# A change to a kernel

A Trainium2 kernel in Tile. Each change is traced through the code before it is run; then its result is given, and at the end why.

## The inputs

From the reference program:

~~~python
D_MODEL = 2048
BATCH = 1
SEQ = 256
DEPTH = 1
CHUNK = 64
Q_BLOCK = 128
ATT_HEADS = 4
ATT_HEAD_DIM = 128
ATT_V_DIM = 2 * ATT_HEAD_DIM
ATT_WIDTH = ATT_HEADS * ATT_V_DIM
ROPE_THETA = 10000.0
CONV_CH = D_MODEL - ATT_WIDTH
CONV_WIDTH = 31
QK_COLS = ATT_HEADS * 2 * ATT_HEAD_DIM
IN_COLS = 2 * QK_COLS + ATT_WIDTH + 2 * CONV_CH
MIX_WIDTH = ATT_WIDTH + CONV_CH
FFN_HIDDEN = int(math.ceil(8 * D_MODEL / 3 / 256) * 256)
EPS = 1e-6
LN_EPS = 1e-5
kernel_name = "hybrid_diffattn_conformerconv_block"
_drawn_inputs = setup_inputs
def setup_inputs(seed: int = 0) -> dict:
    key = jax.random.key(seed)
    ks = jax.random.split(key, 20)
    f32 = jnp.float32
    L = DEPTH
    d = ATT_HEAD_DIM
    nrm = lambda k, shape, s: jax.random.normal(k, shape, f32) * s
    return {
        "x": jax.random.normal(ks[0], (BATCH, SEQ, D_MODEL), f32),
        "norm1_g": 1.0 + nrm(ks[1], (L, D_MODEL), 0.02),
        "w_in": nrm(ks[2], (L, D_MODEL, IN_COLS), D_MODEL ** -0.5),
        "q_norm_g": 1.0 + nrm(ks[3], (L, d), 0.02),
        "k_norm_g": 1.0 + nrm(ks[4], (L, d), 0.02),
        "lambda_q1": nrm(ks[5], (L, d), 0.1),
        "lambda_k1": nrm(ks[6], (L, d), 0.1),
        "lambda_q2": nrm(ks[7], (L, d), 0.1),
        "lambda_k2": nrm(ks[8], (L, d), 0.1),
        "subln_g": 1.0 + nrm(ks[9], (L, ATT_V_DIM), 0.02),
        "conv_w": nrm(ks[10], (L, CONV_WIDTH, 1, CONV_CH), CONV_WIDTH ** -0.5),
        "conv_b": nrm(ks[11], (L, CONV_CH), 0.02),
        "conv_ln_g": 1.0 + nrm(ks[12], (L, CONV_CH), 0.02),
        "conv_ln_b": nrm(ks[13], (L, CONV_CH), 0.02),
        "w_out": nrm(ks[14], (L, MIX_WIDTH, D_MODEL), MIX_WIDTH ** -0.5),
        "norm2_g": 1.0 + nrm(ks[15], (L, D_MODEL), 0.02),
        "w_gate": nrm(ks[16], (L, D_MODEL, FFN_HIDDEN), D_MODEL ** -0.5),
        "w_up": nrm(ks[17], (L, D_MODEL, FFN_HIDDEN), D_MODEL ** -0.5),
        "w_down": nrm(ks[18], (L, FFN_HIDDEN, D_MODEL), FFN_HIDDEN ** -0.5),
    }
def setup_inputs(seed=0):
    import zlib
    import numpy as np
    out = dict(_drawn_inputs(seed))
    spreads = {}
    factors = {'norm1_g': 2.857,
     'q_norm_g': 5.88,
     'k_norm_g': 5.66,
     'lambda_k2': 3.823,
     'subln_g': 5.333,
     'conv_b': 3.369,
     'conv_ln_g': 6.362,
     'conv_ln_b': 7.004,
     'norm2_g': 4.373}
    for name, (base, spread) in spreads.items():
        noise = np.random.default_rng([zlib.crc32(name.encode()), seed]).standard_normal(out[name].shape)
        drawn = base * np.exp(spread * noise) if base else spread * noise
        out[name] = __import__('jax').numpy.asarray(drawn.astype(out[name].dtype))
    for name, factor in factors.items():
        out[name] = (out[name] * factor).astype(out[name].dtype)
    return out
~~~

## The kernel

This version passes the check below. Parts that the changes do not touch are left out, as marked.

~~~python
import bisect
import math
from collections import deque
from contextlib import ExitStack
import numpy as np
import concourse.bass as bass
import concourse.tile as tile
from concourse import mybir
from concourse.masks import make_identity
from concourse._compat import with_exitstack
F32 = mybir.dt.float32
F32R = mybir.dt.float32r
AF = mybir.ActivationFunctionType
ALU = mybir.AluOpType
AX = mybir.AxisListType
P = 128
D = 2048
S = 256
NM = S // P
CHUNK = 64
H = 4
DH = 128
E = 2 * DH
CC = 1024
NCT = CC // P
W = 31
FF = 5632
KD = D // P
N = 512
LINE = 128
EPS = 1e-6
LN_EPS = 1e-5
LAMBDA_INIT = 0.8 - 0.6 * math.exp(0.0)
THETA = 10000.0
MASKED = -3.0e38
ROWS = (("norm1_g", "g1", KD), ("norm2_g", "g2", KD), ("subln_g", "sg", 2),
        ("conv_b", "cb", NCT), ("conv_ln_g", "lg", NCT), ("conv_ln_b", "lb", NCT))
VECS = ("q_norm_g", "k_norm_g", "lambda_q1", "lambda_k1", "lambda_q2", "lambda_k2")
NR = sum(n for _, _, n in ROWS)
AT = {key: sum(n for _, _, n in ROWS[:i]) for i, (_, key, _) in enumerate(ROWS)}
NK = 2
WARM = 17
XPARTS = (range(0, 1), range(1, 2)) + tuple(range(k, k + 2) for k in range(2, 16, 2))
CONV_BLOCKS = (2, 2, 2, 2)
H_FROM = 5
AHEAD = 2
ROUND_AHEAD, MINUS_AHEAD = 3, 5
RAW_BUFS = 4
AUX = 4
MINUS_FROM = 8
LAG = (3, 2, 6)
HL_BUFS = 4
KTILE_US = 1.30
TAP_US = 0.396
CHAIN_US = 0.127
LO_US = 0.568
FGROUPS = (4, 4, 3)
HK = KD // 2
NS = 4
REST = [k for k in range(KD) if k % HK >= NS]
TWOS = [tuple(REST[i : i + 2]) for i in range(0, len(REST), 2)]
ORDER = "sgGsgGsUUsUu"
FIRST = "gugusGsUsGsU"
Q1, Q6, Q7, Q5, Q2, Q4, Q3, QX = range(8)
PRODUCTS = ((Q6, 5, 1), (Q7, 6, 2), (Q5, 4, 3), (Q1, 0, 5), (Q2, 1, 6), (Q4, 2, 0), (Q3, 3, 4))
DOWN = (dict(pairs=((1, 0), (1, 1), (2, 0)), order=("sgGsgGgsuUuUu",) * 2),
        dict(pairs=((4, 0), (4, 1), (5, 0)), order=("sgGsgGgsuUuUu",) * 2),
        dict(pairs=((8, 0), (8, 1), (9, 0)), order=("sGsGgsUUu", "sGsGGsUUu")))
RAW_AHEAD = 5
LOAD_AHEAD, DMA_AHEAD, SUMS_AHEAD, HI_AHEAD, LO_AHEAD = 9, 5, 5, 4, 3
BLOCKS = 2 * KD + 1
TO_TRANSPOSE = 5
def rope_constants():
    inv = np.float32(THETA) ** (-np.arange(0, DH, 2, dtype=np.float32) / np.float32(DH))
    ang = np.arange(S, dtype=np.float32)[:, None] * inv[None, :].astype(np.float32)
    c, s = np.cos(ang), np.sin(ang)
    return np.ascontiguousarray(
        np.stack([np.concatenate([c, c], -1), np.concatenate([-s, s], -1)], 1).astype(np.float32)
    )
@with_exitstack
def tile_block(
    ctx: ExitStack,
    tc: tile.TileContext,
    x, xt, conv_w, vecs, rope, wts, out, placed_at,
):
    nc = tc.nc
    PSUM = bass.MemoryType.PSUM
    act, dve, pool, pe, sp = nc.scalar, nc.vector, nc.gpsimd, nc.tensor, nc.sync
    const = ctx.enter_context(tc.tile_pool(name="const", bufs=1))
    wp = ctx.enter_context(tc.tile_pool(name="wp", bufs=4))
    early = ctx.enter_context(tc.tile_pool(name="early", bufs=2))
    prestack = ExitStack()
    pre = prestack.enter_context(tc.tile_pool(name="pre", bufs=2))
    once = prestack.enter_context(tc.tile_pool(name="once", bufs=1))
    small = prestack.enter_context(tc.tile_pool(name="small", bufs=4))
    acc_ps = ctx.enter_context(tc.tile_pool(name="acc", bufs=4, space=PSUM))
    aux_ps = ctx.enter_context(tc.tile_pool(name="aux", bufs=AUX, space=PSUM))
    h = [pre.tile([P, D], F32, tag=f"h{m}", name=f"h{m}", bufs=1) for m in range(NM)]
    rstd2 = [const.tile([P, 1], F32, tag=f"rstd2_{m}", name=f"rstd2_{m}") for m in range(NM)]
    ident = const.tile([P, P], F32, tag="ident", name="ident")
    make_identity(nc, ident)
    arena = [const.tile([P, BLOCKS, P], F32R, tag=f"l{x}", name=f"l{x}") for x in ("hi", "lo")]
    neghalf = once.tile([P, 8], F32, tag="neghalf", name="neghalf")
    pool.memset(neghalf, -0.5)
    def warm_up(n):
        warm = aux_ps.tile([P, N], F32, tag="aux", name="ps_warm")
        for _ in range(n):
            pe.transpose(warm[:, :P], ident, ident)
    warm_up(WARM)
    cols = once.tile([P, NR], F32, tag="cols", name="cols")
    halves_of_x = [early.tile([P, HK, S], F32, tag="wb", name="xt") for _ in range(2)]
    def x_load(ks, queue):
        i, k = divmod(ks[0], HK)
        n = len(ks)
        queue.dma_start(out=halves_of_x[i][:, k : k + n].rearrange("p k s -> p (k s)"),
                        in_=xt[:, NR + ks[0] * S : NR + (ks[0] + n) * S])
    head = pre.tile([P, NK * N], F32, tag="lod", name="head", bufs=1)[:, : NR + S]
    act.dma_start(out=head, in_=xt[:, : NR + S])
    x_load(XPARTS[1], act)
    pool.tensor_scalar(cols, head[:, :NR], 1.0, 0.0, ALU.mult, ALU.add)
    act.copy(small.tile([P, 8], F32, tag="rsq", name="first"), neghalf)
    def col(key, k):
        return cols[:, AT[key] + k : AT[key] + k + 1]
    cw = pre.tile([P, LINE * 2], F32, tag="cw", name="cw", bufs=1)[:, : NCT * W].rearrange("p (c w) -> p c w", c=NCT)
    gcs = {}
    neg_lam = once.tile([P, 1], F32, tag="neg_lam", name="neg_lam")
    rt = pre.tile([P, NM, 2, DH], F32, tag="vb", name="rt")
    gb = pre.tile([P, 2, DH], F32, tag="att", name="gb", bufs=4)
    lamv = pre.tile([P, 4, DH], F32, tag="vc", name="lamv")
    def late_loads():
        sp.dma_start(out=cw.rearrange("p c w -> p (c w)"), in_=conv_w)
        for t, v in ((gb, vecs[:2]), (lamv, vecs[2:])):
            sp.dma_start(out=t, in_=v.rearrange("(o v) d -> o v d", o=1).to_broadcast(list(t.shape)))
        sp.dma_start(out=rt, in_=rope.rearrange("(m p) c d -> p m c d", p=P))
    def late_constants():
# ... lines 136 to 142 left out
        for i, key in enumerate("qk"):
            for m in range(NM):
                t = pre.tile([P, 2, DH], F32, tag=f"gcs{key}{m}", name=f"gcs{key}{m}", bufs=1)
# ... lines 146 to 149 left out
        lp = pre.tile([P, 2, DH], F32, tag="att", name="lp", bufs=4)
        for i in range(2):
            pool.tensor_tensor(lp[:, i, :], lamv[:, 2 * i, :], lamv[:, 2 * i + 1, :], ALU.mult)
        yield from lag(4)
        dve.tensor_reduce(ls, lp, AX.X, ALU.add)
    ls = once.tile([P, 2], F32, tag="ls", name="ls")
    def negative_lambda():
        le = once.tile([P, 2], F32, tag="le", name="le")
        act.activation(le, ls, AF.Exp)
        pool.tensor_tensor(neg_lam, le[:, 1:2], le[:, 0:1], ALU.subtract)
        pool.tensor_scalar(neg_lam, neg_lam, 1.0, -LAMBDA_INIT, ALU.mult, ALU.add)
    def rsqrt_mean(dst, ss, n, eps):
        k = dst.shape[-1]
        t = small.tile([P, 8], F32, tag="rsq", name="rsq")
        pool.tensor_scalar(t[:, :k], ss, 1.0 / n, eps, ALU.mult, ALU.add)
        pool.tensor_tensor(dst, t[:, :k], neghalf[:, :k], ALU.pow)
    slot = [0]
    halves = {}
    def lhs_pair(pfx, k):
        if k % 2 == 0:
            halves[pfx] = lhs_two(pfx, k)
        return tuple(t[:, k % 2, :] for t in halves[pfx])
    def lhs_two(pfx, k):
        at = slot[0] % (KD // 2) * 4
        slot[0] += 1
        return arena_two(at)
    def arena_two(at):
        return tuple(a[:, at : at + 4].rearrange("p (k m) c -> p k (m c)", k=2) for a in arena)
    def split_scaled(pair, src, scale):
        hi, lo = pair
        act.activation(hi, src, AF.Copy, scale=scale)
        dve.scalar_tensor_tensor(lo, src, scale, hi.bitcast(F32), ALU.mult, ALU.subtract)
    running = []
    def start(gen):
        running.append(gen)
    def resume():
        for g in list(running):
            if next(g, StopIteration) is StopIteration:
                running.remove(g)
    def lag(n):
        for _ in range(n):
            yield
    held = [0]
    def room(n, hold=0):
        while held[0] + n > AUX:
            yield
        held[0] += hold
# ... lines 197 to 199 left out
    def spend(us):
        credit[0] -= us
    def run_side():
        credit[0] = min(credit[0] + KTILE_US, KTILE_US)
        while side and credit[0] > 0:
            side_step()
    def side_step():
        two = side[:2]
        turn[0] += 1
        q = two[turn[0] % len(two)]
        spend(TAP_US if len(two) > 1 else TAP_US + CHAIN_US)
        q.popleft()()
        if not q:
            side.remove(q)
    chunks = []
    before = {}
    def block(w, cols, ks, xs, done=None, bkey=None, first=True, last=True, spare=False, cuts=()):
        ks = list(ks)
        cols = [(cols, N)] if isinstance(cols, int) else cols
# ... lines 219 to 222 left out
        while i < len(ks):
            part = ks[i : i + (cuts.pop(0) if cuts else NK * N // width)]
            i += len(part)
            chunks.append(dict(w=w, k0=part[0], nk=len(part), cols=cols, width=width, xs=xs, bkey=bkey,
                               first=part[0] == ks[0] and first, last=last and i == len(ks),
                               done=done if i == len(ks) else None, spare=spare, by_dma=False,
                               load=load_chunk, round=round_chunk,
                               split=split_chunk, multiply=multiply))
    next_weight = [0]
    def weights(parts):
        n = sum(w for _, _, _, w in parts)
        src = wts[next_weight[0] : next_weight[0] + P * n].rearrange("(p n) -> p n", n=n)
        placed_at.append((next_weight[0], n, parts))
        next_weight[0] += P * n
        return src
    def load_chunk(c):
        view = lambda t: t.rearrange("p (k n) -> p k n", n=c["width"])[:, : c["nk"]]
        c["view"] = view
        if c.get("spare_raw"):
            c["raw"] = view(early.tile([P, 4 * N], F32, tag="wb", name="raw")[:, : NK * N])
        else:
            c["raw"] = view(wp.tile([P, NK * N], F32, tag="raw", name="raw", bufs=RAW_BUFS))
        ks = c["ks"] if "ks" in c else range(c["k0"], c["k0"] + c["nk"])
        c["src"] = src = weights([(c["w"], k, col, n) for k in ks for col, n in c["cols"]])
        sp.dma_start(out=c["raw"].rearrange("p k n -> p (k n)"), in_=src)
    def minus_chunk(c):
        c["lo"] = c["view"](pre.tile([P, NK * N], F32R, tag="lod", name="lod", bufs=1))
        act.activation(c["lo"], c["raw"], AF.Copy, scale=-1.0)
        pool.dma_start(out=c["lo"].rearrange("p k n -> p (k n)"), in_=c["src"].bitcast(F32R), accum_op=ALU.add)
    def round_chunk(c):
        c["hi"] = c["view"](wp.tile([P, NK * N], F32R, tag="whi", name="whi", bufs=HL_BUFS))
        act.copy(c["hi"], c["raw"])
        if c["by_dma"]:
            c["lo"] = c["view"](wp.tile([P, NK * N], F32R, tag="wlo", name="wlo", bufs=HL_BUFS))
            act.activation(c["lo"], c["raw"], AF.Copy, scale=-1.0)
            pool.dma_start(out=c["lo"].rearrange("p k n -> p (k n)"), in_=c["src"].bitcast(F32R), accum_op=ALU.add)
    def split_chunk(c):
        if "lo" not in c:
            c["lo"] = c["view"](wp.tile([P, NK * N], F32R, tag="wlo", name="wlo", bufs=HL_BUFS))
            dve.tensor_tensor(c["lo"], c["raw"], c["hi"].bitcast(F32), ALU.subtract)
            spend(LO_US * c["nk"] * c["width"] / N)
    def operand(xs, k):
        while (pair := xs(k)) is None:
            while side:
                side_step()
            resume()
        return pair
    accs = {}
    def multiply(c):
        hi, lo = c["hi"], c["lo"]
        key = c["bkey"]
        if c["first"]:
            if c["spare"]:
# ... lines 276 to 278 left out
                accs[key] = [aux_ps.tile([P, N], F32, tag="aux", name="acc") for _ in range(NM)]
            else:
                accs[key] = [acc_ps.tile([P, N], F32, tag="acc", name="acc") for _ in range(NM)]
# ... lines 282 to 284 left out
        def first_half(m, j):
            ms = slice(m * P, (m + 1) * P)
            xhi, xlo = operand(c["xs"], c["k0"] + j)
            pe.matmul(ps[m], xhi[:, ms], hi[:, j, :], start=c["first"] and j == 0, stop=False)
            pe.matmul(ps[m], xlo[:, ms], hi[:, j, :], start=False, stop=False)
        def second_half(m, j):
            ms = slice(m * P, (m + 1) * P)
            xhi, _ = operand(c["xs"], c["k0"] + j)
            pe.matmul(ps[m], xhi[:, ms], lo[:, j, :], start=False, stop=c["last"] and j == nk - 1)
# ... lines 294 to 313 left out
    def earlier(at, i, n):
        k = bisect.bisect_left(at, i) - n
        return at[k] if k >= 0 else None
    def may_load(i):
        c = chunks[i]
        if "kind" not in c:
            return False
        if "sides" in c:
            o = earlier(pair_at, i, 2)
            return "hi" in forms and (o is None or o in parted)
        o = earlier(two_at, i, RAW_BUFS)
        return o is None or o in parted or (o in rounded and chunks[o]["by_dma"])
    def load_until(n, forced=False):
        while loaded[0] < min(n, len(chunks)):
            i = loaded[0]
            if not (forced or may_load(i)):
                return
            loaded[0] += 1
            if i in before:
                before[i]()
            chunks[i]["load"](chunks[i])
    def may_sum(i):
        o = earlier(pair_at, i, 1)
        return "sides" not in chunks[i] or (loaded[0] > i and (o is None or o in parted))
    def sums_of(i):
        c = chunks[i]
        if "sides" in c and "t" not in c:
            load_until(i + 1, True)
            o = earlier(pair_at, i, 1)
            if o is not None:
                part_of(o)
            pair_sums(c)
    def minus_of(i):
        load_until(i + 1, True)
        minus_chunk(chunks[i])
    def may_round_raw(t, i):
        c = chunks[i]
        if "sides" not in c:
            return True
        o = earlier(pair_at, i, 2)
        return loaded[0] > i and o is not None and o < t
    def round_of(i):
        if i not in rounded:
            rounded.add(i)
            load_until(i + 1, True)
            sums_of(i)
            chunks[i]["round"](chunks[i])
    def part_of(i):
        if i not in parted:
            parted.add(i)
            round_of(i)
            chunks[i]["split"](chunks[i])
    def run_chunks():
        n = len(chunks)
        pair_at.extend(i for i, c in enumerate(chunks) if "sides" in c)
        two_at.extend(i for i, c in enumerate(chunks) if "kind" in c and "sides" not in c)
        at = dict(part=0, dma=0, sums=0, round=0, minus=0, raw=0)
        first = next(i for i, c in enumerate(chunks) if "kind" in c)
        def until(what, do, stop, only=lambda c: True, may=lambda i: True):
            while at[what] < min(n, stop) and may(at[what]):
                if only(chunks[at[what]]):
                    do(at[what])
                at[what] += 1
# ... lines 377 to 399 left out
    rstd1 = [once.tile([P, 1], F32, tag=f"rstd1_{m}", name=f"rstd1_{m}") for m in range(NM)]
    ss1 = [small.tile([P, D // N], F32, tag=f"ss1_{m}", name=f"ss1_{m}", bufs=1) for m in range(NM)]
    def square_sum(src, accum, **kw):
        junk = pre.tile([P, N], F32, tag="junk", name="junk", bufs=1)
        act.activation(junk[:, : src.shape[-1]], src, AF.Square, accum_out=accum, **kw)
    def h_load(i):
        m, cs = i % NM, slice(i // NM * D // 2, (i // NM + 1) * D // 2)
        sp.dma_start(out=h[m][:, cs], in_=x[m * P : (m + 1) * P, cs])
        h_loaded.append(i)
    h_loaded = []
    def x_part(ks):
        for k in ks:
            xT[k] = lhs_pair("x", k)
            src = halves_of_x[k // HK][:, k % HK] if k else head[:, NR:]
            split_scaled(xT[k], src, col("g1", k) if k > 1 else head[:, AT["g1"] + k : AT["g1"] + k + 1])
    def x_rest():
# ... lines 416 to 425 left out
        for m in range(NM):
            ss = small.tile([P, 1], F32, tag="ss1", name="ss1")
# ... lines 428 to 432 left out
    NB = N // P
    HN = N // 2
    UP = NB * (S + W - 1)
    upad = [pre.tile([P, -(-UP // LINE) * LINE], F32, tag=f"upad{b}", name=f"upad{b}", bufs=1)[:, :UP].rearrange(
# ... lines 437 to 439 left out
    y = pre.tile([P, NCT, S], F32, tag="y", name="y", bufs=1)
    def glu_done(c0, nct, ps):
# ... lines 442 to 446 left out
        for m in range(NM):
            sig.append(pre.tile([P, HN], F32, tag="p1", name="sig"))
# ... lines 449 to 451 left out
        for m in range(NM):
            u = pre.tile([P, HN], F32, tag="wt", name="u", bufs=4)
# ... lines 454 to 458 left out
        pt = aux_ps.tile([P, 2, S], F32, tag="aux", name="ps_u")
# ... lines 460 to 469 left out
    def tap(k, ct):
        src = upad[ct // NB][:, ct % NB, k : k + S]
        wk = cw[:, ct, k : k + 1]
        dve.scalar_tensor_tensor(y[:, ct, :], src, wk, y[:, ct, :], ALU.mult, ALU.add)
        if k == W - 1:
            tapped[ct // NB] += 1
            if tapped[ct // NB] == NB:
                start(conv_back(ct // NB))
    tapped = [0, 0]
    ytok = {}
    stats = [small.tile([P, 2, dve.BN_STATS_DIM], F32, tag=f"stats{m}", name=f"stats{m}", bufs=1) for m in range(NM)]
    mixc = {}
    mixa = {}
    def conv_back(b):
# ... lines 484 to 486 left out
        for m in range(NM):
            pt = aux_ps.tile([P, N], F32, tag="aux", name="ps_y")
# ... lines 489 to 504 left out
        act.activation(small.tile([P, 8], F32, tag="rsq", name="first"), neghalf, AF.Silu)
        mv = small.tile([P, NM, 2], F32, tag="mv", name="mv", bufs=1)
        for m in range(NM):
            dve.bn_aggr(mv[:, m, :], stats[m].rearrange("p a b -> p (a b)"))
        lnr = small.tile([P, NM], F32, tag="lnr", name="lnr", bufs=1)
        rsqrt_mean(lnr, mv[:, :, 1], 1.0, LN_EPS)
        lnb = small.tile([P, NM], F32, tag="lnb", name="lnb", bufs=1)
# ... lines 512 to 519 left out
        for b in range(2):
            for t in range(NB // 2):
                yield from room(1)
                pt = aux_ps.tile([P, 2, S], F32, tag="aux", name="ps_ln")
# ... lines 524 to 527 left out
                for j in range(2):
                    ct = b * NB + 2 * t + j
                    z = pre.tile([P, N], F32, tag="va", name="z")[:, :S]
                    act.activation(z, pt[:, j, :], AF.Silu, bias=col("lb", ct), scale=col("lg", ct))
                    hi = pre.tile([P, S], F32R, tag="mchi", name=f"mchi{ct}", bufs=NCT)
                    lo = pre.tile([P, S], F32R, tag="mclo", name=f"mclo{ct}", bufs=NCT)
# ... lines 534 to 538 left out
    v_sb = [pre.tile([P, H * E], F32, tag=f"v{m}", name=f"v{m}", bufs=1) for m in range(NM)]
    qkT = {key: pre.tile([P, 2 * H, S], F32, tag=f"{key}T", name=f"{key}T", bufs=1) for key in "qk"}
# ... lines 541 to 554 left out
    def qk_rows(key, b, m, ps):
        G = N // DH
        spend(1.65)
        ss = small.tile([P, G], F32, tag="ssq", name="ssq")
        for j in range(G):
            square_sum(ps[:, j * DH : (j + 1) * DH], ss[:, j : j + 1], scale=rstd1[m])
        f = small.tile([P, G], F32, tag="fq", name="fq")
        rsqrt_mean(f, ss, DH, EPS)
        pool.tensor_scalar(f, f, rstd1[m], 0.0, ALU.mult, ALU.add)
        yield from lag(LAG[0])
        qn = pre.tile([P, G, DH], F32, tag="va", name="qn")
# ... lines 566 to 568 left out
        t1 = pre.tile([P, G, DH], F32, tag="vb", name="t1")
        t2 = pre.tile([P, G, DH], F32, tag="vc", name="t2")
        tab = gcs[key, m]
        hd = DH // 2
        bc = lambda ap, n: ap.unsqueeze(1).to_broadcast([P, G, n])
        dve.tensor_tensor(t1, qn, bc(tab[:, 0, :], DH), ALU.mult)
        dve.tensor_tensor(t2[:, :, :hd], qn[:, :, hd:], bc(tab[:, 1, :hd], hd), ALU.mult)
        dve.tensor_tensor(t2[:, :, hd:], qn[:, :, :hd], bc(tab[:, 1, hd:], hd), ALU.mult)
        dve.tensor_tensor(t1, t1, t2, ALU.add)
        yield from lag(LAG[2])
        yield from room(1)
        pt = aux_ps.tile([P, G, P], F32, tag="aux", name="ps_qk")
        for j in range(G):
            pe.transpose(pt[:, j, :], t1[:, j, :], ident)
        act.copy(qkT[key][:, b * G : (b + 1) * G, m * P : (m + 1) * P], pt)
        placed.add((key, b, m))
    wTs = {}
    def attend_scores(hd):
# ... lines 587 to 589 left out
        for m in range(NM):
            L = (m + 1) * P
            sc = aux_ps.tile([P, 2, S], F32, tag="aux", name="ps_s")
# ... lines 593 to 599 left out
        for m in range(NM):
            L = (m + 1) * P
            sc = scs[m]
            dve.memset(sc[:CHUNK, :, L - CHUNK : L], MASKED)
            nmx = small.tile([P, 2], F32, tag="nmx", name="nmx")
# ... lines 605 to 608 left out
        for m in range(NM):
            L = (m + 1) * P
            pr = pre.tile([P, 2, S], F32, tag="pr", name="pr", bufs=4)
            sm = small.tile([P, 2], F32, tag="sm", name="sm")
# ... lines 613 to 620 left out
        for m in range(NM):
            r = small.tile([P, 2], F32, tag="r", name="r")
            dve.reciprocal(r, sms[m])
            a1 = small.tile([P, 1], F32, tag="a1", name="a1")
# ... lines 625 to 630 left out
        for m in range(NM):
            L = (m + 1) * P
            p1 = pre.tile([P, S], F32, tag="p1", name="p1")
# ... lines 634 to 637 left out
        for m in range(NM):
            L = (m + 1) * P
            wt = pre.tile([P, S], F32, tag="wt", name="wt", bufs=4)
            dve.scalar_tensor_tensor(wt[:, :L], prs[m][:, 0, :L], rs[m][:, 0:1], p1s[m][:, :L], ALU.mult, ALU.add)
            wts.append(wt)
        spend(0.4)
        yield from lag(4)
        yield from room(1)
        pt = aux_ps.tile([P, 3, P], F32, tag="aux", name="ps_wt")
# ... lines 647 to 649 left out
        wT = qkT["q"][:, 2 * hd : 2 * hd + 2, :].rearrange("p g s -> p (g s)")[:, : 3 * P].rearrange("p (k s) -> p k s", k=3)
        act.copy(wT, pt)
        wTs[hd] = wT
    def v_done(b, ps):
        for m in range(NM):
            act.activation(v_sb[m][:, b * N : (b + 1) * N], ps[m], AF.Copy, scale=rstd1[m])
        yield
        for hd in (2 * b, 2 * b + 1):
            start(attend_values(hd))
            yield
    def attend_values(hd):
# ... lines 661 to 666 left out
        o = aux_ps.tile([P, NM, E], F32, tag="aux", name="ps_o")
# ... lines 668 to 672 left out
        ss = small.tile([P, NM], F32, tag="sso", name="sso")
        for m in range(NM):
            square_sum(o[:, m, :], ss[:, m : m + 1])
        r = small.tile([P, NM], F32, tag="ro", name="ro")
        rsqrt_mean(r, ss, E, EPS)
        yield from lag(2)
        for m in range(NM):
            at_ = pre.tile([P, E], F32, tag="att", name="att", bufs=4)
# ... lines 681 to 685 left out
        pt = aux_ps.tile([P, 2, S], F32, tag="aux", name="ps_at")
# ... lines 687 to 689 left out
        pairs = [lhs_pair("a", 2 * hd + e) if hd >= 2 else tuple(
            pre.tile([P, S], F32R, tag=t, name=t, bufs=4) for t in ("mahi", "malo")) for e in range(2)]
        for e, (hi, _) in enumerate(pairs):
            act.activation(hi, pt[:, e, :], AF.Copy, scale=col("sg", e))
        for e, (hi, lo) in enumerate(pairs):
            dve.scalar_tensor_tensor(lo, pt[:, e, :], col("sg", e), hi.bitcast(F32), ALU.mult, ALU.subtract)
            mixa[2 * hd + e] = hi, lo
        spend(-0.9)
    hT = {}
    hn = []
    ss2 = [once.tile([P, 4], F32, tag=f"ss2_{m}", name=f"ss2_{m}") for m in range(NM)]
    def out_done(n, ps):
        cs = slice(n * N, (n + 1) * N)
        for m in range(NM):
            dve.tensor_tensor(h[m][:, cs], h[m][:, cs], ps[m], ALU.add)
        for m in range(NM):
            pool.dma_start(out=out[m * P : (m + 1) * P, cs], in_=h[m][:, cs])
# ... lines 707 to 709 left out
        for t in range(0, N // P, 2):
            k = n * (N // P) + t
            yield from room(1)
            pt = aux_ps.tile([P, 2, S], F32, tag="aux", name="ps_h")
# ... lines 714 to 716 left out
            if k % HK == 0:
                hn.append(early.tile([P, HK, S], F32, tag="wb", name="hn"))
# ... lines 719 to 721 left out
            hi, lo = lhs_two("h", k)
            act.copy(hi, rows)
            dve.tensor_tensor(lo, rows, hi.bitcast(F32), ALU.subtract)
            for i in range(2):
                hT[k + i] = (hi[:, i, :], lo[:, i, :])
            yield
        for m in range(NM):
            square_sum(h[m][:, cs], ss2[m][:, n : n + 1])
        if n == D // N - 1:
            yield
            for m in range(NM):
                ss = small.tile([P, 1], F32, tag="ssh", name="ssh")
                dve.tensor_reduce(ss, ss2[m], AX.X, ALU.add)
                rsqrt_mean(rstd2[m], ss, D, EPS)
            yield
            yield
            prestack.close()
            ffn["pool"] = fp = ctx.enter_context(tc.tile_pool(name="ffn", bufs=1))
            spare_lhs.extend(fp.tile([P, 2, 2, S], F32R, tag=f"a{x}", name=f"a{x}") for x in ("hi", "lo"))
            start(make_forms())
    ffn = {}
    actT = {}
    sil = {}
    def silu_done(ps):
        yield
        for m in range(NM):
            sil[m] = ffn["pool"].tile([P, N], F32, tag=f"sum{m}", name="sil")
            act.activation(sil[m], ps[m], AF.Silu, scale=rstd2[m])
    def up_done(j, ps):
        fp = ffn["pool"]
        aa = []
        for m in range(NM):
            a = fp.tile([P, N], F32, tag=f"sum{2 + m}", name="a")
# ... lines 755 to 759 left out
        for t in range(NB // 2):
            pts.append(acc_ps.tile([P, 2, S], F32, tag="acc", name="ps_a"))
            transpose_two(pts[t], aa, t)
        for t in range(NB // 2):
            act.copy(down[0]["at"][j, t][0], pts[t])
        yield
        for t in range(NB // 2):
            hi, lo = down[0]["at"][j, t]
            dve.tensor_tensor(lo, pts[t], hi.bitcast(F32), ALU.subtract)
            down[0]["ready"].add((j, t))
    def transpose_two(pt, aa, t):
        for i in range(2):
            for m in range(NM):
                c = (2 * t + i) * P
                pe.transpose(pt[:, i, m * P : (m + 1) * P], aa[m][:, c : c + P], ident)
    def group_of(j):
        return next((g for g in range(len(FGROUPS)) if j < sum(FGROUPS[: g + 1])), None)
    def place(g):
        pairs = DOWN[g]["pairs"]
        at = 7 * len(pairs)
        fhi, flo = (a[:, :at].rearrange("p (f q) c -> p f q c", f=7) for a in arena)
        twos = [(j, t) for j in range(sum(FGROUPS[:g]), sum(FGROUPS[: g + 1])) for t in range(2) if (j, t) not in pairs]
        free = [arena_two(i) for i in range(at, BLOCKS - 3, 4)]
        free += [tuple(a[:, i] for a in spare_lhs) for i in range(2)]
        assert len(free) >= len(twos)
        down[g] = dict(forms=(fhi, flo), pairs=pairs, twos=twos, at=dict(zip(twos, free)), ready=set())
    down = {}
    spare_lhs = []
    def transposed(j, aa):
        g = group_of(j)
        if g not in down:
            place(g)
        d = down[g]
        for t in range(N // P // 2):
            pt = aux_ps.tile([P, 2, S], F32, tag="aux", name="ps_a")
            transpose_two(pt, aa, t)
            if (j, t) in d["pairs"]:
                yield from pair_forms(j, t, pt)
            else:
                hi, lo = d["at"][j, t]
                if j == FF // N - 1:
                    a = ffn["pool"].tile([P, 2, S], F32, tag=f"sum{2 * t}", name="ac")
                    act.copy(a, pt)
                    pt = a
                act.copy(hi, pt)
                yield from lag(3)
                dve.tensor_tensor(lo, pt, hi.bitcast(F32), ALU.subtract)
            d["ready"].add((j, t))
            yield from lag(2)
    def pair_forms(j, t, pt):
        fp = ffn["pool"]
        q = down[group_of(j)]["pairs"].index((j, t))
        fhi, flo = (f[:, :, q] for f in down[group_of(j)]["forms"])
        a = fp.tile([P, 2, NM, P], F32, tag="sum0", name="af")
        act.copy(a, pt)
        a11, a21, a12, a22 = a[:, 0, 0], a[:, 0, 1], a[:, 1, 0], a[:, 1, 1]
        act.copy(fhi[:, :2], a[:, :, 0])
        act.activation(fhi[:, 2], a22, AF.Copy, scale=-1.0)
        yield from lag(2)
        f = fp.tile([P, 4, P], F32, tag="sum2", name="fs")
        dve.scalar_tensor_tensor(f[:, 1], a21, -1.0, a22, ALU.mult, ALU.subtract)
        dve.scalar_tensor_tensor(f[:, 2], f[:, 1], -1.0, a11, ALU.mult, ALU.subtract)
        dve.tensor_tensor(f[:, 3], a11, a21, ALU.subtract)
        dve.tensor_tensor(f[:, 0], a12, f[:, 2], ALU.subtract)
        dve.tensor_tensor(flo[:, :2], a[:, :, 0], fhi[:, :2].bitcast(F32), ALU.subtract)
        dve.scalar_tensor_tensor(flo[:, 2], a22, -1.0, fhi[:, 2].bitcast(F32), ALU.mult, ALU.subtract)
        yield from lag(2)
        act.copy(fhi[:, 3:], f)
        yield from lag(2)
        dve.tensor_tensor(flo[:, 3:], f, fhi[:, 3:].bitcast(F32), ALU.subtract)
    forms = {}
    def make_forms():
        fp = ffn["pool"]
        load_pair(chunks[pair_at[0]])
        rep = fp.tile([P, S], F32, tag="sum1", name="rep")
        for m in range(NM):
            act.activation(rep[:, m * P : (m + 1) * P], ident, AF.Identity, bias=rstd2[m], scale=0.0)
        yield from lag(2)
        ps = aux_ps.tile([P, N], F32, tag="aux", name="ps_r")
        for m in range(NM):
            pe.transpose(ps[:, m * P : (m + 1) * P], rep[:, m * P : (m + 1) * P], ident)
        yield
        rb = fp.tile([P, S], F32, tag="sum2", name="rb")
        act.copy(rb, ps[:, :S])
        yield
        for i in range(2):
            for k in range(0, HK, 4):
                t = hn[i][:, k : k + 4, :]
                dve.tensor_tensor(t, t, rb.unsqueeze(1).to_broadcast([P, 4, S]), ALU.mult)
                yield from lag(1 if i == 0 else 2)
        nr = HK - NS
        chi = fp.tile([P, 2 * nr, S], F32R, tag="chi", name="chi")
        clo = fp.tile([P, 2 * nr, S], F32R, tag="clo", name="clo")
        for i in range(2):
            act.copy(chi[:, i * nr : (i + 1) * nr], hn[i][:, NS:])
        yield
        pair_sums(chunks[pair_at[0]])
        yield
        for i in range(2):
            dve.tensor_tensor(clo[:, i * nr : (i + 1) * nr], hn[i][:, NS:],
                              chi[:, i * nr : (i + 1) * nr].bitcast(F32), ALU.subtract)
            yield from lag(2 - i)
        forms.update(plain={k: (chi[:, i, :], clo[:, i, :]) for i, k in enumerate(REST)})
        a11, a21 = (hn[0][:, :NS, m * P : (m + 1) * P] for m in range(NM))
        a12, a22 = (hn[1][:, :NS, m * P : (m + 1) * P] for m in range(NM))
        fhi = fp.tile([P, 7, NS, P], F32R, tag="fhi", name="fhi")
        flo = fp.tile([P, 7, NS, P], F32R, tag="flo", name="flo")
        f = fp.tile([P, 7, NS, P], F32, tag="wh", name="sums", bufs=2)[:, :4]
        dve.scalar_tensor_tensor(f[:, 1], a21, -1.0, a22, ALU.mult, ALU.subtract)
        dve.scalar_tensor_tensor(f[:, 2], f[:, 1], -1.0, a11, ALU.mult, ALU.subtract)
        act.copy(fhi[:, 0], a11)
        act.copy(fhi[:, 1], a12)
        act.activation(fhi[:, 2], a22, AF.Copy, scale=-1.0)
        yield from lag(2)
        dve.tensor_tensor(f[:, 3], a11, a21, ALU.subtract)
        dve.tensor_tensor(f[:, 0], a12, f[:, 2], ALU.subtract)
        yield
        for i, a in ((0, a11), (1, a12)):
            dve.tensor_tensor(flo[:, i], a, fhi[:, i].bitcast(F32), ALU.subtract)
        yield
        act.copy(fhi[:, 3:], f)
        round_raw(chunks[pair_at[0]])
        dve.scalar_tensor_tensor(flo[:, 2], a22, -1.0, fhi[:, 2].bitcast(F32), ALU.mult, ALU.subtract)
        yield from lag(2)
        dve.tensor_tensor(flo[:, 3:], f, fhi[:, 3:].bitcast(F32), ALU.subtract)
        forms.update(hi=fhi, lo=flo)
    def load_pair(c):
        if "b" in c:
            return
        queue = sp
        if c is chunks[pair_at[0]]:
            c["b"] = ffn["pool"].tile([P, 7, N], F32, tag="wl", name="wb0", bufs=2)[:, :4]
            queue = pool
        else:
            c["b"] = early.tile([P, 4, N], F32, tag="wb", name="wb")
        src = weights([(w, k, col, N) for w, col in c["sides"] for k in c["ks"]])
        queue.dma_start(out=c["b"].rearrange("p k n -> p (k n)"), in_=src)
    def pair_sums(c):
        b = c["b"]
        c["t"] = t = ffn["pool"].tile([P, 4, N], F32, tag="wt", name="wt")
        dve.tensor_tensor(t[:, 2:4], b[:, 1:3], b[:, 0:1].to_broadcast([P, 2, N]), ALU.subtract)
        dve.tensor_tensor(t[:, 1], b[:, 1], t[:, 3], ALU.add)
        dve.tensor_tensor(t[:, 0], t[:, 1], b[:, 3], ALU.subtract)
    def round_raw(c):
        if "hi" not in c:
            c["hi"] = ffn["pool"].tile([P, 7, N], F32R, tag="wh", name="wh", bufs=2)
            act.copy(c["hi"][:, 4:], c["b"][:, 1:])
    def round_pair(c):
        round_raw(c)
        act.copy(c["hi"][:, :4], c["t"])
    def split_pair(c):
        c["lo"] = ffn["pool"].tile([P, 7, N], F32R, tag="wl", name="wl", bufs=2)
        dve.tensor_tensor(c["lo"][:, 4:], c["b"][:, 1:], c["hi"][:, 4:].bitcast(F32), ALU.subtract)
        dve.tensor_tensor(c["lo"][:, :4], c["t"], c["hi"][:, :4].bitcast(F32), ALU.subtract)
    def sum_bank(c, i):
        sums = c["sums"]
        if i not in sums:
            tag, pool_ = ("acc", acc_ps) if i < 4 else ("aux", aux_ps)
            sums[i] = pool_.tile([P, N], F32, tag=tag, name=f"q{i}")
        return sums[i]
    def multiply_pair(c):
        while not c["ready"](c):
            resume()
        (fhi, flo), p = c["forms"](), c["p"]
        products = PRODUCTS[3:4] + PRODUCTS[:3] + PRODUCTS[4:] if c["done"] else PRODUCTS
        for n, (q, f, w) in enumerate(products):
            ps = sum_bank(c, q)
            first, last = c["first"].get(q), c["last"].get(q)
            pe.matmul(ps, fhi[:, f, p, :], c["hi"][:, w], start=bool(first), stop=False)
            pe.matmul(ps, flo[:, f, p, :], c["hi"][:, w], start=False, stop=False)
            pe.matmul(ps, fhi[:, f, p, :], c["lo"][:, w], start=False, stop=bool(last))
            if n == 0 and c["done"]:
                halfway["w1"] = ffn["pool"].tile([P, N], F32, tag="sum0", name="sum0")
                act.copy(halfway["w1"], ps)
            if n in (1, 3, 5):
                resume()
# ... lines 936 to 938 left out
    def multiply_two(c):
        while not c["ready"](c):
            resume()
        hi, lo, plain = c["hi"], c["lo"], c["plain"](c)
        qs = (Q3, QX) if c["kind"] == "u" else (Q2, Q4)
        def first_half(m, i):
            ms = slice(m * P, (m + 1) * P)
            ps = sum_bank(c, qs[m])
            pe.matmul(ps, plain[i][0][:, ms], hi[:, i, :], start=i == 0 and bool(c["first"].get(qs[m])), stop=False)
            pe.matmul(ps, plain[i][1][:, ms], hi[:, i, :], start=False, stop=False)
        def second_half(m, i):
            ms = slice(m * P, (m + 1) * P)
            pe.matmul(sum_bank(c, qs[m]), plain[i][0][:, ms], lo[:, i, :], start=False,
                      stop=i == 1 and bool(c["last"].get(qs[m])))
        if c is chunks[-1]:
# ... lines 954 to 969 left out
        if c["done"]:
            start(c["done"](c["sums"]))
    def fast_block(order, side_u, side_g, pairs, twos, **kw):
        units, sums = [], {}
        left = dict(s=list(pairs), g=list(twos), u=list(twos))
        for unit in order:
            kind = unit.lower()
            p, ks = left[kind].pop(0)
            c = dict(kind=kind, sums=sums, done=None, first={}, last={}, p=p, ks=ks, by_dma=unit.isupper(), **kw)
            if kind == "s":
                c.update(sides=(side_u, side_g), load=load_pair, round=round_pair, split=split_pair,
                         multiply=multiply_pair, uses=[q for q, _, _ in PRODUCTS])
            else:
                w, col = side_g if kind == "g" else side_u
                c.update(w=w, nk=2, width=N, cols=[(col, N)], load=load_chunk, round=round_chunk, split=split_chunk,
                         multiply=multiply_two, uses=(Q3, QX) if kind == "u" else (Q2, Q4))
            units.append(c)
        assert not any(left.values())
        for q in range(8):
            users = [c for c in units if q in c["uses"]]
            users[0]["first"][q] = users[-1]["last"][q] = True
        chunks.extend(units)
        return units
    def gate_up_block(j, order):
        units = fast_block(order, ("w_up", j * N), ("w_gate", j * N), [(k, (k, k + HK)) for k in range(NS)],
                           [(None, ks) for ks in TWOS], ready=lambda c: "hi" in forms,
                           forms=lambda: (forms["hi"], forms["lo"]),
                           plain=lambda c: [forms["plain"][k] for k in c["ks"]])
        [c for c in units if c["kind"] == "s"][-1]["done"] = products_done
        units[-1].update(done=lambda sums: block_done(j, sums), prompt=True)
    def down_block(g, n):
        last = g == len(FGROUPS) - 1 and n == D // N - 2
        ks = lambda jt: (jt[0] * (N // P) + 2 * jt[1], jt[0] * (N // P) + 2 * jt[1] + 1)
        pairs = DOWN[g]["pairs"]
        twos = [(j, t) for j in range(sum(FGROUPS[:g]), sum(FGROUPS[: g + 1])) for t in range(2) if (j, t) not in pairs]
        units = fast_block(DOWN[g]["order"][n // 2], ("w_down", n * N), ("w_down", (n + 1) * N),
                           [(q, ks(jt)) for q, jt in enumerate(pairs)], [(jt, ks(jt)) for jt in twos],
                           ready=lambda c: g in down and (pairs[c["p"]] if c["kind"] == "s" else c["p"]) in down[g]["ready"],
                           forms=lambda: down[g]["forms"],
                           plain=lambda c: [tuple(t[:, i, :] for t in down[g]["at"][c["p"]]) for i in range(2)])
        s = [c for c in units if c["kind"] == "s"][-1]
        s["done"] = lambda sums: down_products(n, sums, last)
        units[-1].update(done=lambda sums: down_done(n, sums, last), prompt=True)
    halfway = {}
    def bank_sums(q):
        fp = ffn["pool"]
        w1 = halfway.pop("w1")
        u2, u3, w4 = (fp.tile([P, N], F32, tag=f"sum{i}", name=f"sum{i}") for i in range(1, 4))
        dve.tensor_tensor(u2, q[Q6], w1, ALU.add)
        dve.tensor_tensor(u3, q[Q7], u2, ALU.add)
        dve.tensor_tensor(w4, q[Q5], u3, ALU.add)
        dve.tensor_tensor(u2, q[Q5], u2, ALU.add)
        dve.tensor_tensor(w1, q[Q2], w1, ALU.add)
        dve.tensor_tensor(u3, q[Q4], u3, ALU.add)
        halfway.update(g=(w1, u3), u=(u2, w4))
    def products_done(q):
        bank_sums(q)
        for t in halfway["g"]:
            act.activation(t, t, AF.Silu)
        yield
    def block_done(j, q):
        while "g" not in halfway:
            yield
        g, u = halfway.pop("g"), halfway.pop("u")
        for m, i in enumerate((Q3, QX)):
            dve.tensor_tensor(u[m], q[i], u[m], ALU.add)
        for m in range(NM):
            dve.tensor_tensor(u[m], u[m], g[m], ALU.mult)
        yield from lag(TO_TRANSPOSE)
        yield from transposed(j, u)
    def add_to_out(m, n, t):
        pool.dma_start(out=out[m * P : (m + 1) * P, n * N : (n + 1) * N], in_=t, accum_op=ALU.add)
    def down_products(n, q, last):
        so_far = None
        if last:
            so_far = ffn["pool"].tile([P, 4, N], F32, tag="wt", name="so_far")[:, :NM]
            pool.dma_start(out=so_far, in_=out[:, n * N : (n + 1) * N].rearrange("(m p) n -> p m n", p=P))
        bank_sums(q)
        for m in range(NM):
            add_to_out(m, n + 1, halfway["g"][m])
        yield
        if last:
            for m in range(NM):
                dve.tensor_tensor(halfway["u"][m], halfway["u"][m], so_far[:, m], ALU.add)
        halfway["added"] = True
    def down_done(n, q, last):
        while "added" not in halfway:
            yield
# ... lines 1058 to 1061 left out
        w = N // parts
        for m, i in enumerate((Q3, QX)):
            for part in range(parts):
                ws = slice(part * w, (part + 1) * w)
                dve.tensor_tensor(u[m][:, ws], q[i][:, ws], u[m][:, ws], ALU.add)
                if last:
                    sp.dma_start(out=out[m * P : (m + 1) * P, n * N + part * w : n * N + (part + 1) * w], in_=u[m][:, ws])
# ... lines 1069 to 1073 left out
    QC, KC, VC, AC, GC = 0, 1024, 2048, 3072, 4096
# ... lines 1075 to 1077 left out
    for nct in CONV_BLOCKS:
        block("w_in", [(GC + c0 * P, nct * P), (AC + c0 * P, nct * P)], range(KD), fx,
              lambda ps, c0=c0, nct=nct: glu_done(c0, nct, ps),
              cuts=[len(p) for p in XPARTS] if c0 == 0 else ())
        c0 += nct
    for b in range(2):
        block("w_in", KC + b * N, range(KD), fx, lambda ps, b=b: qk_done("k", b, ps))
        block("w_in", QC + b * N, range(KD), fx, lambda ps, b=b: qk_done("q", b, ps))
    for b in range(2):
        block("w_in", VC + b * N, range(KD), fx, lambda ps, b=b: v_done(b, ps))
    for ks, first, last in ((range(0, 4), True, False), (range(4, 6), False, False), (range(6, 8), False, False),
                            (range(8, 16), False, True)):
        for n in range(3):
            block("w_out", n * N, ks, fm, (lambda ps, n=n: out_done(n, ps)) if last else None,
# ... lines 1092 to 1097 left out
    for g, nb in enumerate(FGROUPS):
        for j in range(j0, j0 + nb):
            if j:
                gate_up_block(j, FIRST if j == 1 else ORDER)
                continue
            block("w_gate", j * N, range(KD), fh, silu_done)
            block("w_up", j * N, range(KD), fh, lambda ps, j=j: up_done(j, ps))
            chunks[-1]["prompt"] = True
        for n in range(0, D // N, 2):
# ... lines 1107 to 1109 left out
        before[c] = lambda part=part: x_load(part, sp)
    before[0] = lambda: (x_part(XPARTS[0]), start(x_rest()))
    for i in range(2 * NM):
        x_first = before.get(H_FROM + i, lambda: None)
        before[H_FROM + i] = lambda i=i, x_first=x_first: (x_first(), h_load(i))
    before[len(XPARTS) + 1] = lambda: start(late_constants())
    run_chunks()
_FLAT = {"x": (S, D)}
_WEIGHTS = {"w_in": (D, 5120), "w_out": (D, D), "w_gate": (D, FF), "w_up": (D, FF), "w_down": (FF, D)}
def kernel(**inputs):
    import concourse.bacc as _bacc
    from concourse.bass_utils import run_bass_kernel_spmd as _run
    nc = _bacc.Bacc("TRN2", target_bir_lowering=False, num_devices=1, dynamic_dma_scratch_size=2048)
    arrays, args = {}, []
    given = {name: np.asarray(inputs[name]).reshape(shape) for name, shape in _FLAT.items()}
    given["xt"] = given["x"].reshape(S, KD, P).transpose(2, 1, 0).reshape(P, KD * S)
    given["conv_w"] = np.asarray(inputs["conv_w"]).reshape(W, NCT, P).transpose(2, 1, 0).reshape(P, NCT * W)
    gains = np.concatenate([np.asarray(inputs[name]).reshape(n, P) for name, _, n in ROWS]).T
    given["xt"] = np.concatenate([gains, given["xt"]], axis=1)
    given["vecs"] = np.concatenate([np.asarray(inputs[name]).reshape(1, DH) for name in VECS])
    given["rope"] = rope_constants()
    total = sum(a * b for a, b in _WEIGHTS.values())
    flat = np.empty(total, np.float32)
    given["wts"] = flat
    for name, a in given.items():
        a = np.ascontiguousarray(a)
        arrays[f"in_{name}_dram"] = a
        args.append(nc.dram_tensor(f"in_{name}_dram", a.shape, mybir.dt.from_np(a.dtype), kind="ExternalInput").ap())
    args.append(nc.dram_tensor("out_0_dram", (S, D), F32, kind="ExternalOutput").ap())
    placed_at = []
    with tile.TileContext(nc) as tc, tc.manual_schedule():
        tile_block(tc, *args, placed_at)
    ws = {name: np.asarray(inputs[name], dtype=np.float32).reshape(shape) for name, shape in _WEIGHTS.items()}
    assert sum(P * n for _, n, _ in placed_at) == total
    for o, n, parts in placed_at:
        tiles = [ws[w][k * P : (k + 1) * P, col : col + c] for w, k, col, c in parts]
        flat[o : o + P * n] = np.concatenate(tiles, axis=1).ravel()
    r = _run(nc, [arrays], core_ids=[0])
    return np.asarray(r.results[0]["out_0_dram"]).reshape(1, S, D)
~~~

## The check

Each version is built for the chip and then run in the instruction-level simulator with its race detector on. The run must end, and the outputs must be finite and agree with the reference within bounds. A version can fail by a data race, a semaphore race, a deadlock, NaN or inf, wrong values, a read of memory that it has not written, or a refusal by the build. The simulator fills memory that was never written with NaN and refuses most reads of bytes that still belong to an earlier tile. Tile gives a tile its slot at its first write; tiles of one tag take their slots in the order in which the code first writes them, while other ready work may be reordered; a deadlock over slots is found when the kernel is built.

## Change 1, to the kernel above

~~~diff
--- before.py
+++ after.py
@@ -62,13 +62,14 @@
 ORDER = "sgGsgGsUUsUu"
 FIRST = "gugusGsUsGsU"
 Q1, Q6, Q7, Q5, Q2, Q4, Q3, QX = range(8)
-PRODUCTS = ((Q6, 5, 1), (Q7, 6, 2), (Q5, 4, 3), (Q1, 0, 5), (Q2, 1, 6), (Q4, 2, 0), (Q3, 3, 4))
-DOWN = (dict(pairs=((1, 0), (1, 1), (2, 0)), order=("sgGsgGgsuUuUu",) * 2),
-        dict(pairs=((4, 0), (4, 1), (5, 0)), order=("sgGsgGgsuUuUu",) * 2),
-        dict(pairs=((8, 0), (8, 1), (9, 0)), order=("sGsGgsUUu", "sGsGGsUUu")))
+PRODUCTS = ((Q6, 5, 0), (Q7, 6, 1), (Q5, 4, 2), (Q1, 0, 5), (Q2, 1, 6), (Q4, 2, 3), (Q3, 3, 4))
+DOWN = (dict(pairs=((1, 0), (1, 1), (2, 0), (2, 1)), order=("sgGsgGsuUsUu",) * 2),
+        dict(pairs=((4, 0), (4, 1), (5, 0), (5, 1)), order=("sgGsgGsuUsUu",) * 2),
+        dict(pairs=((8, 0), (8, 1), (9, 0), (10, 0)), order=("sGsgssUu",) * 2))
 RAW_AHEAD = 5
 LOAD_AHEAD, DMA_AHEAD, SUMS_AHEAD, HI_AHEAD, LO_AHEAD = 9, 5, 5, 4, 3
-BLOCKS = 2 * KD + 1
+BLOCKS = 2 * KD
+SPARE = 3
 TO_TRANSPOSE = 5
 def rope_constants():
     inv = np.float32(THETA) ** (-np.arange(0, DH, 2, dtype=np.float32) / np.float32(DH))
@@ -737,7 +738,7 @@
             yield
             prestack.close()
             ffn["pool"] = fp = ctx.enter_context(tc.tile_pool(name="ffn", bufs=1))
-            spare_lhs.extend(fp.tile([P, 2, 2, S], F32R, tag=f"a{x}", name=f"a{x}") for x in ("hi", "lo"))
+            spare_lhs.extend(fp.tile([P, SPARE, 2, S], F32R, tag=f"a{x}", name=f"a{x}") for x in ("hi", "lo"))
             start(make_forms())
     ffn = {}
     actT = {}
@@ -780,7 +781,7 @@
         fhi, flo = (a[:, :at].rearrange("p (f q) c -> p f q c", f=7) for a in arena)
         twos = [(j, t) for j in range(sum(FGROUPS[:g]), sum(FGROUPS[: g + 1])) for t in range(2) if (j, t) not in pairs]
         free = [arena_two(i) for i in range(at, BLOCKS - 3, 4)]
-        free += [tuple(a[:, i] for a in spare_lhs) for i in range(2)]
+        free += [tuple(a[:, i] for a in spare_lhs) for i in range(SPARE)]
         assert len(free) >= len(twos)
         down[g] = dict(forms=(fhi, flo), pairs=pairs, twos=twos, at=dict(zip(twos, free)), ready=set())
     down = {}
@@ -896,21 +897,22 @@
         queue.dma_start(out=c["b"].rearrange("p k n -> p (k n)"), in_=src)
     def pair_sums(c):
         b = c["b"]
-        c["t"] = t = ffn["pool"].tile([P, 4, N], F32, tag="wt", name="wt")
-        dve.tensor_tensor(t[:, 2:4], b[:, 1:3], b[:, 0:1].to_broadcast([P, 2, N]), ALU.subtract)
-        dve.tensor_tensor(t[:, 1], b[:, 1], t[:, 3], ALU.add)
-        dve.tensor_tensor(t[:, 0], t[:, 1], b[:, 3], ALU.subtract)
+        c["t"] = t = ffn["pool"].tile([P, 3, N], F32, tag="wt", name="wt")
+        dve.tensor_tensor(t[:, 1:3], b[:, 1:3], b[:, 0:1].to_broadcast([P, 2, N]), ALU.subtract)
+        dve.tensor_tensor(t[:, 0], b[:, 1], t[:, 2], ALU.add)
+        dve.tensor_tensor(b[:, 0], t[:, 0], b[:, 3], ALU.subtract)
     def round_raw(c):
         if "hi" not in c:
             c["hi"] = ffn["pool"].tile([P, 7, N], F32R, tag="wh", name="wh", bufs=2)
             act.copy(c["hi"][:, 4:], c["b"][:, 1:])
     def round_pair(c):
         round_raw(c)
-        act.copy(c["hi"][:, :4], c["t"])
+        act.copy(c["hi"][:, :3], c["t"])
+        act.copy(c["hi"][:, 3], c["b"][:, 0])
     def split_pair(c):
         c["lo"] = ffn["pool"].tile([P, 7, N], F32R, tag="wl", name="wl", bufs=2)
-        dve.tensor_tensor(c["lo"][:, 4:], c["b"][:, 1:], c["hi"][:, 4:].bitcast(F32), ALU.subtract)
-        dve.tensor_tensor(c["lo"][:, :4], c["t"], c["hi"][:, :4].bitcast(F32), ALU.subtract)
+        dve.tensor_tensor(c["lo"][:, :3], c["t"], c["hi"][:, :3].bitcast(F32), ALU.subtract)
+        dve.tensor_tensor(c["lo"][:, 3:], c["b"], c["hi"][:, 3:].bitcast(F32), ALU.subtract)
     def sum_bank(c, i):
         sums = c["sums"]
         if i not in sums:
@@ -1042,7 +1044,7 @@
     def down_products(n, q, last):
         so_far = None
         if last:
-            so_far = ffn["pool"].tile([P, 4, N], F32, tag="wt", name="so_far")[:, :NM]
+            so_far = ffn["pool"].tile([P, 3, N], F32, tag="wt", name="so_far")[:, :NM]
             pool.dma_start(out=so_far, in_=out[:, n * N : (n + 1) * N].rearrange("(m p) n -> p m n", p=P))
         bank_sums(q)
         for m in range(NM):
@@ -1119,7 +1121,7 @@
 def kernel(**inputs):
     import concourse.bacc as _bacc
     from concourse.bass_utils import run_bass_kernel_spmd as _run
-    nc = _bacc.Bacc("TRN2", target_bir_lowering=False, num_devices=1, dynamic_dma_scratch_size=2048)
+    nc = _bacc.Bacc("TRN2", target_bir_lowering=False, num_devices=1, dynamic_dma_scratch_size=1024)
     arrays, args = {}, []
     given = {name: np.asarray(inputs[name]).reshape(shape) for name, shape in _FLAT.items()}
     given["xt"] = given["x"].reshape(S, KD, P).transpose(2, 1, 0).reshape(P, KD * S)
~~~

### Trace

1. The diff, hunk by hunk.
- `PRODUCTS`: weight indices 1,2,3,0 for Q6,Q7,Q5,Q4 become 0,1,2,3.
- `DOWN`: four pairs per group instead of three, new order strings; group 2 gains pair (10,0).
- `BLOCKS` 33 to 32 (arena tags `lhi`, `llo`); `SPARE = 3`.
- `spare_lhs` (tags `ahi`, `alo`): [P,2,2,S] to [P,3,2,S]; `place` lists three spare slots.
- `pair_sums`: tag `wt` to [P,3,N]; the fourth sum is written into `b[:, 0]`.
- `round_pair`, `split_pair`: new slices of `hi`, `lo`, and new reads of `b[:, 0]`.
- `so_far`: tag `wt`, three rows.
- `dynamic_dma_scratch_size` 2048 to 1024.

2. Do the products keep their weights? Old: t2=b1-b0, t3=b2-b0, t1=b1+t3, t0=t1-b3, at hi indices 2,3,1,0. New: t1=b1-b0, t2=b2-b0, t0=b1+t2, b0'=t0-b3, at indices 1,2,0,3. Q6 old 1, new 0: b1+b2-b0 in both. Q7 old 2, new 1: b1-b0. Q5 old 3, new 2: b2-b0. Q4 old 0, new 3: b1+b2-b0-b3. Indices 4,5,6 stay b1,b2,b3. All seven agree.

3. The in-place write of `b[:, 0]`. `t[:, 1:3]` reads the loaded b0; the third operation overwrites it, and Tile tracks both on one tile. A second `pair_sums` on one chunk would use b0' as b0. `sums_of` guards with `"t" not in c`. The unguarded call in `make_forms` serves `pair_at[0]`: `may_sum` needs `loaded[0] > i`, and `may_load` needs `"hi" in forms`, which is set at the end of `make_forms`. The forced paths depend on `run_chunks`, which is left out.

4. `round_pair` and `split_pair`. `round_of` calls `sums_of(i)` before `round`, so b0' exists when `act.copy(c["hi"][:, 3], c["b"][:, 0])` reads it. `round_raw` reads only `b[:, 1:]`, so an early call is unaffected. `lo[:, 3:]` is 4 rows against `b` (b0',b1,b2,b3) and `hi[:, 3:]`; `lo[:, :3]` is 3 rows against `t`. All operands are SBUF from partition 0, `hi` is read through `bitcast(F32)`. `split_pair` already read `b` and `t` last, so tags `wb`, `wt`, `wl` are released at the same point. For `wb0` in tag `wl` (bufs=2), `lo` takes the second slot while `wb0` is read. `so_far` takes `[:, :NM]` of three rows, in range.

5. Order strings against unit counts. Groups 0 and 1 have 8 (j,t), 4 pairs, 4 twos. "sgGsgGsuUsUu": s at 0,3,6,9; g at 1,2,4,5; u at 7,8,10,11; 4/4/4. Group 2 has 6 (j,t): 4 pairs, twos (9,1),(10,1). "sGsgssUu": s at 0,2,4,5; g at 1,3; u at 6,7; 4/2/2. `assert not any(left.values())` holds. Every g unit (Q2, Q4) precedes the last s unit, whose `done` calls `bank_sums`; the last unit is u.

6. `place`. `at = 28`; `a[:, :28]` splits as f=7, q=4. `range(28, 29, 4)` gives one two at blocks 28 to 31, inside 32. With three spares `free` is 4, equal to the twos of groups 0 and 1. `lhs_two` reaches `7*4 + 4 = 32`, also inside.

7. Group 0: do the new homes overwrite `hT` while it is still read? The j=0 blocks read `fh`, and the twos are (0,0),(0,1),(3,0),(3,1). (0,0) now lands on arena blocks 28 to 31. Old: at=21, free 21, 25, 29, spare, spare, with (0,0) on 21 to 24 and (0,1) on 25 to 28, also arena. `up_done` writes these after the last w_up matmul is issued; it is the block's `done`. With `hT` filling all eight slots, the write is a write-after-read on the `arena` tile, which Tile orders. The transposes feeding it depend on those same matmuls through `ps`. Pair forms begin at j=1, when `chi`, `clo`, `fhi`, `flo` are the operands. No live `hT` is lost.

8. Group change. Group 1's first write is (4,0), a pair, into forms slot q=0, in `block_done(4)`, after all down blocks of group 0 are issued. Old code wrote (4,0) first as well. Group 1's twos (6,0),(6,1),(7,0),(7,1) and group 2's (9,1),(10,1) follow later still.

9. The new case: pair (10,0) at `j == FF // N - 1`. `pair_forms` copies `pt` into a new `sum0` tile at once, which frees the aux bank as the old `ac` copy (tag `sum0`, t=0) did. The inputs `aa` are `u = (u2, w4)`, tags `sum1` and `sum3`; `g` on `sum0`, `sum2` is finished after the multiply. So `af` (`sum0`) and `fs` (`sum2`) find their slots releasable. t=1 then takes `ac` on `sum2`, after `fs` is read by the last `flo` subtract, issued earlier.

10. Does the down block of group 2 interleave with that generator and close a slot cycle? Unit 0 (8,0), G (9,1), s (8,1) are ready and can be issued while j=10 is in `lag`. Unit 0 opens banks Q6,Q7,Q5,Q1 (acc) and Q2,Q4,Q3 (three aux of four). One aux slot remains for `ps_a`, used by t=0 and then t=1; QX is first written at unit 6. `ps_a` t=0 is released by `act.copy(a, pt)`. `ps_a` t=1 is released by the copy into `ac`, which needs `fs` released by DVE and ACT work issued earlier. Unit 3, g (10,1), spins on `ready` with `resume()` until both finish, so (10,0) is ready before unit 5. `halfway["w1"]` on `sum0` comes at unit 5, after `af` is read. `u2`, `w4` on `sum1`, `sum3` follow the t=1 transposes. No cycle appears in the printed lines.

11. Group 0 and 1 heads: "sgG s g G": g units are (0,0),(0,1),(3,0),(3,1) in group 0 and (6,0),(6,1),(7,0),(7,1) in group 1; the last j is needed at units 4 and 5, through the same spin. There `pt` is held over `lag(3)` in the one free aux slot and released by the DVE subtract; QX opens at unit 7. Adjacent s units at 4 and 5 in group 2 meet `may_load`, `may_sum` and the `part_of(o)` call in `sums_of`, which issues the split of the earlier pair before the new `wt` tile is written. The lookahead itself is in `run_chunks`, left out.

12. Space per partition. Arena: 2 × 512 B less = -1024. Spare: 2 × 2048 B more = +4096. `wt`: -2048. Net +1024 in the `ffn` phase, balanced if the scratch cut frees 1024 B. The earlier phase shrinks. The full total cannot be formed.

13. The scratch cut. The Trainium skill, "DMA: Bandwidth & Descriptors", places the software descriptor rings in an SBUF carveout, and "Debugging Trainium Hangs" names overflow of it on the Pool queue as a cause of hangs. Pool DMAs here: accumulates over [128,1024] (128 runs), `out` stores, `wb0`, and `so_far` with 128 × 2 runs, all unchanged in shape. The Trainium skill does not say how many descriptors 1024 holds. This stays open.

14. Weighing. Algebra, counts, slot homes and tag order close on printed lines; no fault is certain. Possible faults, in order met: a build refusal over space or the smaller scratch, a slot deadlock at build from the new orders, a descriptor stall at run. The riskiest new access is the read of the overwritten `b[:, 0]`, closed by `sums_of(i)` before `round` and the guard `"t" not in c`. The forecast is a pass.

Verdict before the run: it passes the check (chance of passing: 66 in 100).

### Result

The version passed the check. It also gave the right result on a Trainium2 chip.

## Why change 1 passed

A near version deadlocked:

~~~text
DeadlockException: Deadlock detected!
Tile ps_a_8501 (needed by I-8502, InstMatmult from kernel.py::775) is waiting for a slot of tag 'aux' of pool 'aux' (bufs=4); all of that tag's slots are held by q4_8376, q5_8380, q6_8384, q7_8472.
Tile wh_8491 (needed by I-8492, InstTensorCopy from kernel.py::907) is waiting for a slot of tag 'wh' (without tag= or offset=, a tile's tag is its name) of pool 'ffn' (bufs=2); all of that tag's slots are held by wh_8356, wh_8424.
Tile wb_8532 (needed by I-8533, InstDMACopy from kernel.py::897) is waiting for a slot of tag 'wb' (without tag= or offset=, a tile's tag is its name) of pool 'early' (bufs=2); all of that tag's slots are held by wb_8397, wb_8466.
[cut]
~~~

From that version to this one:

~~~diff
--- before.py
+++ after.py
@@ -66,5 +66,5 @@
 DOWN = (dict(pairs=((1, 0), (1, 1), (2, 0), (2, 1)), order=("sgGsgGsuUsUu",) * 2),
         dict(pairs=((4, 0), (4, 1), (5, 0), (5, 1)), order=("sgGsgGsuUsUu",) * 2),
-        dict(pairs=((8, 0), (8, 1), (9, 0), (10, 0)), order=("sGsUsgsu", "sGsgssUu")))
+        dict(pairs=((8, 0), (8, 1), (9, 0), (10, 0)), order=("sGsgssUu",) * 2))
 RAW_AHEAD = 5
 LOAD_AHEAD, DMA_AHEAD, SUMS_AHEAD, HI_AHEAD, LO_AHEAD = 9, 5, 5, 4, 3
~~~

The tightest place is the PSUM tag `aux` in the first down block of group 2, where (10,0) and (10,1) are still being transposed. The rule comes from the code: `sum_bank` puts indices 4 to 7 (Q2, Q4, Q3, QX) in `aux_ps`, `AUX = 4`, and `transposed` needs one more `aux` slot for `ps_a`.

In "sGsgssUu" the first s unit opens q4, q5, q6. QX opens at unit 6, after unit 3 (g, (10,1)) has waited on `ready`. `transposed` adds (10,0) and then (10,1), so both `ps_a` tiles are written while one slot is free.

The near version used "sGsUsgsu" for `n // 2 == 0`. Its unit 3 is u on (9,1), which needs nothing from j=10, so `qs = (Q3, QX)` opens QX early. The message shows this: `ps_a_8501` waits for `aux`, held by q4, q5, q6, q7. Those banks are released in `bank_sums` and `down_done`, which follow the g unit on (10,1) and the s unit on (10,0), and these need a `ps_a` transpose. The message does not say which t it is. The `wh` and `wb` waits are likely consequences. The `DOWN` orders before the change, and `ORDER`, also put every u after the last g; `FIRST` does not, and it follows j=0, whose `ps_a` tiles come from `acc_ps`. The slot deadlock is found at build, so the near version never reached a chip.

The trace in hindsight. The forecast was right. Step 10 decided it: three aux banks open at unit 0, QX first written at unit 6, one slot left for `ps_a`. That is the count the near version breaks. Step 11 made the same check for groups 0 and 1 (QX at unit 7). Steps 3 and 11 rested partly on the left-out `run_chunks`, and step 7 assumed `hT` fills all eight arena slots. The pass settles the space doubt of step 12. The right result on the chip settles the scratch doubt of step 13 for this kernel's Pool DMAs.

To carry over. When the unit order or pair list of a block changes and its accumulators can fill a PSUM tag, find the unit that opens the last slot. Check that every operand still needing a temporary tile of that tag is ready before that unit is issued.
